# A change to a kernel

A Trainium2 kernel in raw Bass. Each change is traced through the code before it is run; then its result is given, and at the end why.

## The inputs

From the reference program:

~~~python
D_MODEL = 1024
BATCH = 1
SEQ = 256
DEPTH = 2
N_MIXERS = 2
N_META = 16
GDN_HEADS = 8
GDN_HEAD_DIM = 128
GDN_WIDTH = GDN_HEADS * GDN_HEAD_DIM
GDN_CONV = 4
CHUNK = 64
META_PAD = (-N_META) % CHUNK
SC_WIDTH = D_MODEL
SC_CONV = 3
D_FF = 2816
FFN_CONV = 3
N_LAYERS_A = (DEPTH + 1) // 2
N_LAYERS_B = DEPTH // 2
ALPHA = (2.0 * DEPTH) ** 0.25
BETA_INIT = (8.0 * DEPTH) ** -0.25
LN_EPS = 1e-5
RMS_EPS = 1e-6
L2_EPS = 1e-6
DEPTH_2 = 1
FOURIER_GROUPS = 4
FOURIER_WIDTH = D_MODEL // 2
FOURIER_GROUP_DIM = FOURIER_WIDTH // FOURIER_GROUPS
MLA_HEADS = 8
QK_NOPE_DIM = 64
QK_ROPE_DIM = 32
V_HEAD_DIM = (D_MODEL // 2) // MLA_HEADS
Q_LORA_RANK = 384
KV_LORA_RANK = 256
Q_BLOCK = 128
ROPE_THETA = 10000.0
NORM_EPS = 1e-6
N_ADA = 9
W_IN_COLS = FOURIER_WIDTH + Q_LORA_RANK + KV_LORA_RANK + QK_ROPE_DIM + 2 * D_MODEL
SPLIT_1 = FOURIER_WIDTH
SPLIT_2 = SPLIT_1 + Q_LORA_RANK
SPLIT_3 = SPLIT_2 + KV_LORA_RANK
SPLIT_4 = SPLIT_3 + QK_ROPE_DIM
_drawn_inputs = setup_inputs
def setup_inputs(seed=0):
    out = dict(first_inputs(seed))
    for name, value in second_inputs(seed + 1).items():
        if name != "x":
            out[name + "_2"] = value
    return out
def setup_inputs(seed=0):
    import zlib
    import numpy as np
    out = dict(_drawn_inputs(seed))
    spreads = {}
    factors = {'a_norm': 8.0,
     'ada_b_2': 4.644,
     'ffn1_norm_2': 8.0,
     'mix_norm_2': 8.0,
     'q_norm_2': 8.0,
     'w_q_up_2': 8.0,
     'kv_norm_2': 8.0,
     'w_kv_up_2': 4.573,
     'w_mla_out_2': 4.599,
     'ffn2_norm_2': 64.0,
     'final_norm_2': 8.847}
    for name, (base, spread) in spreads.items():
        noise = np.random.default_rng([zlib.crc32(name.encode()), seed]).standard_normal(out[name].shape)
        drawn = base * np.exp(spread * noise) if base else spread * noise
        out[name] = __import__('jax').numpy.asarray(drawn.astype(out[name].dtype))
    for name, factor in factors.items():
        out[name] = (out[name] * factor).astype(out[name].dtype)
    return out
~~~

## The kernel

This version passes the check below. Parts that the changes do not touch are left out, as marked.

~~~python
from contextlib import ExitStack
import numpy as np
import concourse.bass as bass
from concourse import mybir
F32 = mybir.dt.float32
F32R = mybir.dt.float32r
I32 = mybir.dt.int32
ALU = mybir.AluOpType
ACT = mybir.ActivationFunctionType
AX = mybir.AxisListType
P = 128
D = 1024
# ... lines 13 to 21 left out
NBLK = 2 * HEADS + 1
MB = NBLK - 1
GROUPS = [(0, 4), (4, 4), (8, 4), (12, 4), (16, 1)]
ALPHA = (2.0 * 2) ** 0.25
LN_EPS, RMS_EPS, L2_EPS, NORM_EPS = 1e-5, 1e-6, 1e-6, 1e-6
SM_SCALE = 96 ** -0.5
PI_IN = float(np.nextafter(np.float32(np.pi), np.float32(0)))
TWO_PI = (6.28125, 0.0019350051879882812, 3.019916050e-7)
LEVELS = 7
TOP, HALF = LEVELS - 1, P // 2
LOW, HIGH = slice(0, HALF), slice(HALF, P)
HALVES = (LOW, HIGH)
STEPS = [
    (0, 0), (0, 1), (0, 2), (0, 3), (1, 0), (1, 1), (0, 4), (1, 2), (1, 3), (2, 0), (2, 1), (1, 4), (2, 2), (2, 3), (3, 0), (3, 1),
    (2, 4), (3, 2), (3, 3), (4, 0), (4, 1), (3, 4), (4, 2), (4, 3), (5, 0), (5, 1), (5, 2), (5, 3), (6, 0), (6, 1), (6, 2), (6, 3),
]
# ... lines 38 to 44 stand in the diff
SILU_TABLE, SILU_V0, SILU_V1, SILU_Z, META_V0, META_S0, META_O0 = 8, 10, 12, 15, 24, 27, 29
EARLY_Z = 3
ROPE_AT = {13: 0, 14: 1, 15: 2, 17: 3, 19: 4, 20: 5, 22: 6, 23: 7, 24: 8, 25: 9, 27: 10}
WARM_UP = 10
AB = 32
LATE_SPLITS = {16: 0, 18: 1, 21: 2}
# ... lines 51 to 62 stand in the diff
N_F1 = 256
SLOTS = 4
SLOT_BLOCKS = FT // 2
U_V, U_Z = 2 * KT, 3 * KT
class Phase:
    def __init__(self, name, first, units, blocks):
        self.name, self.first, self.units, self.blocks = name, first, units, blocks
def plan():
    first, out = 0, []
# ... lines 72 to 76 left out
    ]:
        out.append(Phase(name, first, units, blocks))
# ... lines 79 to 103 left out
C_IDENT, C_MEAN, C_ONES, C_CAUSAL, C_CAUSAL_META, C_SAME_META, C_LEVEL = range(7)
C_PAIR, C_ONE, C_DIAG = C_LEVEL, C_LEVEL + 1, C_LEVEL + TOP
N_CONST = C_LEVEL + LEVELS
# ... lines 107 to 111 left out
V_ACONV = _place(24 * 4)
# ... lines 113 to 126 left out
def build(nc, io):
    ctx = ExitStack()
    with ctx:
        sem = lambda name: ctx.enter_context(nc.semaphore(name))
# ... lines 131 to 162 left out
        cm = new("cm", [P, N_CONST, P])
# ... lines 164 to 172 left out
        gt = new("gt", [P, NBLK, P])
        bn = new("bn", [P, NBLK, P])
        ex_at = spot[0]
        ex = new("ex", [P, NBLK, P])
        ca = new("ca", [P, NBLK, P])
        gu = new("gu", [P, NBLK, P])
# ... lines 179 to 182 left out
        ot = gt
# ... lines 184 to 220 left out
        ps = [ctx.enter_context(nc.psum_tensor(f"ps{i}", [P, 512], F32)) for i in range(8)]
        raw_loaded = [sem(f"raw_loaded{s}") for s in range(SLOTS)]
        hi_split = sem("hi_split")
        lo_split = sem("lo_split")
        unit_done = sem("unit_done")
        tiles_read = sem("tiles_read")
        ld_x, ld_small, ld_pos, ld_cm, ld_ada = [sem(f"ld_x{j}") for j in range(KT // 2)], sem("ld_small"), sem("ld_pos"), sem("ld_cm"), [sem("ld_ada0"), sem("ld_ada1")]
        ld_c = sem("ld_c")
        ada_done = sem("ada_done")
        rhs_hi, rhs_ready = sem("rhs_hi"), sem("rhs_ready")
        a_tap, a_conv, a_act = sem("a_tap"), sem("a_conv"), sem("a_act")
        f_tap, f_conv, f_gate, hid_hi, hid_ready = sem("f_tap"), sem("f_conv"), sem("f_gate"), sem("hid_hi"), sem("hid_ready")
        mean_mm, xc_ready, sq_ready, var_mm, y_ready, hf_ready = (sem(n) for n in ("mean_mm", "xc_ready", "sq_ready", "var_mm", "y_ready", "hf_ready"))
        sum_ready, guess_ready, eps_ready = sem("sum_ready"), sem("guess_ready"), sem("eps_ready")
        dve_step, act_step = sem("dve_step"), sem("act_step")
        out_done = sem("out_done")
        sums = sb[:, 1, :]
        v_ready, sq_sum, rest_col, rest_row, rstd_col, rstd_row = (sem(n) for n in ("v_ready", "sq_sum", "rest_col", "rest_row", "rstd_col", "rstd_row"))
        ident = cm[:, C_IDENT, :]
        ones = cm[:, C_ONES, :]
        def v1(i):
# ... lines 242 to 249 stand in the diff
        mods_ready, ls_sq, lat_mm, lat_y, lat_hi, lat_ready = (sem(n) for n in ("mods_ready", "ls_sq", "lat_mm", "lat_y", "lat_hi", "lat_ready"))
        four1, pf_ready, four2, f_hi, f_ready = (sem(n) for n in ("four1", "pf_ready", "four2", "f_hi", "f_ready"))
        q_mm, q_read, k_mm, k_read, v_mm, v_read = (sem(n) for n in ("q_mm", "q_read", "k_mm", "k_read", "v_mm", "v_read"))
        rope_ready, s_mm, m_ready2, p_exp, p_ready, t_mm, t_read, o_mm, o_hi, o_ready, gates_ready, lat_v, lat_guess, late_g, late_u = (sem(n) for n in ("rope_ready", "s_mm", "m_ready2", "p_exp", "p_ready", "t_mm", "t_read", "o_mm", "o_hi", "o_ready", "gates_ready", "lat_v", "lat_guess", "late_g", "late_u"))
        ld_dft, ang_ready, cs_ready, y_hi, y_lo = (sem(n) for n in ("ld_dft", "ang_ready", "cs_ready", "y_hi", "y_lo"))
        warm_ready = sem("warm_ready")
        c_ready, b_tap, lo_added = sem("c_ready"), sem("b_tap"), sem("lo_added")
# ... lines 257 to 265 left out
        def group(n, j):
            o = j * P if (j + 1) * P <= n else n - P
            return slice(o, o + P)
        def first_of(bank, g):
            return ps[bank][:, 0:g * P].rearrange("p (g n) -> p g n", n=P)[:, :, 0]
        R = slice(64, 96)
# ... lines 272 to 287 left out
        def gate_places(g):
            if g < WIDE_GATES:
                return ps[6][:, :], ps[7][:, :], ps[5][:, :]
            return ps[5][:, P:2 * P], ps[5][:, 2 * P:3 * P], ps[5][:, 0:P]
        def y_bank(j):
            return ps[5] if j > 1 and j % 2 else ps[2]
        rk, rq = small[:, 360:360 + NBLK], small[:, 360 + NBLK:360 + 2 * NBLK]
# ... lines 295 to 301 stand in the diff
            return small[:, i * NBLK:(i + 1) * NBLK]
        def split_hi(act, t, s, blocks):
            if not blocks:
                return
# ... lines 306 to 308 left out
            nc.scalar.activation(whi[:, s, 0:blocks * P], raw[:, s, 0:blocks * P], ACT.Copy).then_inc(hi_split, 1)
# ... lines 310 to 323 left out
        def bcast(row, n):
            return row.unsqueeze(1).to_broadcast([row.shape[0], n, row.shape[-1]])
# ... lines 326 to 336 left out
        def _(sp):
# ... lines 338 to 342 left out
            for p in PHASES:
                t0, n = p.first // SLOTS, p.units // SLOTS
                begin = 0
                if p.first == 0:
# ... lines 347 to 354 left out
                    sp.dma_start(cm[:], io["cm"]).then_inc(ld_cm, 16)
                    begin = 1
                with sp.Fori(begin, n) as i:
                    load(p, i + t0, i)
            for m in range(KT):
                sp.wait_ge(y_ready, Y_AT[7] + m + 1)
                sp.dma_start(io["out"][:, m, :], outb[:, m, :]).then_inc(out_done, 16)
# ... lines 362 to 374 stand in the diff
            for g in range(TOP_GROUPS):
                b0, n = GROUPS[g]
                pool.wait_ge(unfolded, g + 1)
                pool.wait_ge(mm_y, MERGE_AT[TOP, g] + 1)
                nc.gpsimd.memset(gu[HIGH, b0:b0 + n, LOW], 0.0).then_inc(gu_clear, 1)
# ... lines 380 to 391 left out
        def _(act):
            mine = Steps(act, act_step)
            def rhs_round(version, k, src, n):
                nc.scalar.activation(hhi[:, k, 0:n], src, ACT.Copy).then_inc(rhs_hi, 1)
# ... lines 396 to 411 left out
            def a_kvq(i, before=True):
                for s in range(SLOTS):
# ... lines 414 to 417 left out
                    nc.scalar.activation(tb[:, s % 2, :], ps[s][:, 0:TOK], ACT.Copy,
                                         scale=col(u * 4 + (V_ACONV + 3))).then_inc(a_tap, 1)
# ... lines 420 to 426 left out
            nc.scalar.activation(S_(4), S_(3), ACT.Exp, scale=-1.0).then_inc(g_act, 1)
            nc.scalar.activation(S_(5), S_(1), ACT.Exp, scale=-1.0).then_inc(g_act, 1)
# ... lines 429 to 443 left out
            def a_v(u):
                s = u % SLOTS
                act.wait_ge(unit_done, u + 1)
                nc.scalar.activation(tb[:, s % 2, :], ps[s][:, 0:TOK], ACT.Copy, scale=col(u * 4 + (V_ACONV + 3))).then_inc(a_tap, 1)
            def a_next_hi(u):
                split_hi(act, u // SLOTS + 1, u % SLOTS, KT)
            for u in range(U_V, U_Z - 2):
                a_v(u)
                a_next_hi(u)
# ... lines 453 to 467 stand in the diff
                nc.scalar.activation(gu[HIGH, b0:b0 + n, HIGH], gu[HIGH, b0:b0 + n, LOW], ACT.Copy).then_inc(unfolded, 1)
            def gate_exps(g):
                b0, n = GROUPS[g]
                act.wait_ge(d_diff, OPENS_AT[g] + 1)
                nc.scalar.activation(ex[:, b0:b0 + n, :], ex[:, b0:b0 + n, :], ACT.Exp).then_inc(d_exp, 1)
                nc.scalar.activation(gt[:, b0:b0 + n, :], ps[4][:, 0:n * P].rearrange("p (b t) -> p b t", t=P), ACT.Exp).then_inc(d_exp, 1)
            def gate_second(g):
                b0, n = GROUPS[g]
                act.wait_ge(mm_cb, OPENS_AT[g] + 1)
                for j in range(n):
                    last = nc.scalar.activation(ca[:, b0 + j, :], gate_places(g)[1][:, j * P:(j + 1) * P], ACT.Copy, scale=rk[:, b0 + j:b0 + j + 1])
                last.then_inc(kq_read, 1)
            def turned_rows(f):
                kind, g = ROWS[f]
                b0, n = GROUPS[g]
                act.wait_ge(mm_tr, f + 1)
                for j in range(n):
                    b = b0 + j
                    last = nc.scalar.activation(blocks_at(2, b, 1) if kind else ktm[:, b, :], ps[6][:, j * P:(j + 1) * P], ACT.Copy,
                                                scale=S_(2 if kind else 15)[:, b:b + 1])
                last.then_inc(tr_read, 1)
            def early_z(u):
                act.wait_ge(unit_done, u + 1)
                nc.scalar.activation(zs[:, u - U_Z, :], ps[u % SLOTS][:, 0:N_A], ACT.Copy).then_inc(tiles_read, 1)
# ... lines 492 to 495 left out
            def meta_values():
                act.wait_ge(mm_v0, 1)
                nc.scalar.activation(vn[:, 7, :], ps[4][:, 0:P], ACT.Copy).then_inc(v0_read, 1)
            def meta_state():
                for q in range(2):
                    act.wait_ge(mm_s0, q + 1)
                    nc.scalar.activation(st[:, 4 * q:4 * q + 4, :], ps[6 - 2 * q][:, :], ACT.Copy).then_inc(s_ready, 1)
            def meta_out():
# ... lines 504 to 513 stand in the diff
                    if j < 2:
                        a_next_hi(U_Z - 2 + j)
                    if j == 0:
                        act.wait_ge(a_act, U_Z - 2)
# ... lines 518 to 542 left out
            for c in range(2):
                a_z(U_Z + 2 * c + EARLY_Z)
                for q in range(2):
                    act.wait_ge(mm_vn, 2 * c + q + 1)
                    nc.scalar.activation(vn[:, 4 * q:4 * q + 4, :], ps[6 + q][:, :], ACT.Copy).then_inc(vn_ready, 1)
                a_z(U_Z + 2 * c + EARLY_Z + 1)
                if c:
                    act.wait_ge(o_read, 3)
                    nc.scalar.activation(ex[:, MB, :], ot[:, MB, :], ACT.Square)
                    nc.scalar.activation(ex[:, 0:MB:2, :], ot[:, 0:MB:2, :], ACT.Square).then_inc(sq_gdn, 1)
                for q in range(2):
                    act.wait_ge(mm_o, 2 * c + q + 1)
                    nc.scalar.activation(ot[:, 8 * q + c:8 * q + 8:2, :],
                                         ps[6 + q][:, :].rearrange("p (b t) -> p b t", t=P), ACT.Copy).then_inc(o_read, 1)
            act.wait_ge(o_read, 5)
            nc.scalar.activation(ex[:, HEADS + 1:MB:2, :], ot[:, HEADS + 1:MB:2, :], ACT.Square).then_inc(sq_gdn, 1)
            a_z(U_Z + 7)
            for h in range(HEADS):
                act.wait_ge(og_ready, h + 1)
                nc.scalar.activation(hhi[:, h, 0:N_A], ogb[:, h, :], ACT.Copy).then_inc(rhs_hi, 1)
            def act_hidden(name, n, taps=None):
                def body(t, i, blocks):
                    for p in range(2):
# ... lines 566 to 568 left out
                        if taps is not None:
                            c = j + CONV_AT[name]
                            nc.scalar.activation(tb[:, p, 0:n], ps[s0][:, 0:n], ACT.Copy, scale=col(j * 3 + taps)).then_inc(f_tap, 1)
# ... lines 572 to 579 left out
                        nc.scalar.activation(ahi[:, j, 0:n], ab[:, p, 0:n], ACT.Copy).then_inc(hid_hi, 1)
# ... lines 581 to 611 left out
            def act_norm(i, n, eps, shift, version=None):
# ... lines 613 to 629 left out
                if i < 4:
                    for m in range(KT):
                        act.wait_ge(y_ready, Y_AT[i] + m + 1)
                        if i == 3:
                            nc.scalar.activation(hhi[:, m, 0:n], xb[:, m, 0:n], ACT.Identity, bias=small[:, SHIFT_A + m:SHIFT_A + m + 1],
                                                 scale=a_of(0)(m)).then_inc(rhs_hi, 1)
# ... lines 636 to 647 left out
            def act_hidden_late(name, split_ahead=0):
                def body(t, i, blocks, split=0):
                    for p in range(2):
# ... lines 651 to 659 left out
                        nc.scalar.activation(ahi[:, j, 0:SEQ], ab[:, p, 0:SEQ], ACT.Copy).then_inc(hid_hi, 1)
# ... lines 661 to 682 left out
            def b_cx(t, i, blocks):
                for p in range(2):
                    act.wait_ge(unit_done, t * SLOTS + (2 * p + 1))
                    act.wait_ge(f_conv, (i * 2 + (p + CONV_AT["b_cx"])) * 2 - 2)
                    nc.scalar.activation(tb[:, p, 0:N_F0], ps[2 * p][:, 0:N_F0], ACT.Copy).then_inc(f_tap, 1)
                    split_hi(act, t + 1, 2 * p, blocks)
                    split_hi(act, t + 1, 2 * p + 1, blocks)
            def b_gate(t, i, blocks):
                for s in range(SLOTS):
                    split_hi(act, t + 1, s, blocks)
                    act.wait_ge(tiles_read, t * SLOTS + (SLOTS + s + 1))
                    nc.scalar.activation(ahi[:, i * SLOTS + s, 0:N_B], ab[:, s % 2, 0:N_B], ACT.Copy).then_inc(hid_hi, 1)
# ... lines 695 to 716 left out
            for u in range(X_GA):
                act.wait_ge(unit_done, MIX.first + u + 1)
                b_ = ps[u % SLOTS]
                if u == 0:
                    nc.scalar.activation(krot[64:96, :], b_[64:96, 0:SEQ], ACT.Copy).then_inc(tiles_read, 1)
                elif u < X_UF:
                    nc.scalar.activation(lat[:, u - X_LAT, :], b_[:, 0:SEQ], ACT.Copy).then_inc(tiles_read, 1)
                    act.wait_ge(tiles_read, SLOTS + MIX.first + u + 1)
                    nc.scalar.activation(lsq[:, u - X_LAT, :], lat[:, u - X_LAT, :], ACT.Square).then_inc(ls_sq, 1)
                else:
                    nc.scalar.activation(uf[:, u - X_UF, :], b_[:, 0:SEQ], ACT.Copy).then_inc(tiles_read, 1)
# ... lines 728 to 731 left out
            for j in range(5):
                act.wait_ge(lat_y, j + 1)
                nc.scalar.activation(lhi[:, j, :], lat[:, j, :], ACT.Copy, scale=col(V_QN + j)).then_inc(lat_hi, 1)
# ... lines 735 to 741 left out
            for j in range(4):
# ... lines 743 to 746 left out
                nc.scalar.activation(qt[0:96, 2 * j:2 * j + 2, :], ps[4 + j][0:96, :].rearrange("p (g n) -> p g n", n=SEQ), ACT.Copy).then_inc(q_read, 1)
            mix_splits(X_K, 3)
            for j in range(2):
# ... lines 750 to 753 left out
                nc.scalar.activation(vt[:, j, :], ps[4 + j][:, :], ACT.Copy).then_inc(v_read, 1)
# ... lines 755 to 757 left out
            for j in range(4):
                act.wait_ge(four1, j + 1)
                nc.scalar.activation(pf[:, j // 2, 2 * (j % 2):2 * (j % 2) + 2, :],
                                     ps[4 + j][:, :].rearrange("p (g n) -> p g n", n=SEQ), ACT.Copy).then_inc(pf_ready, 1)
            for u in range(X_GB + 2, X_GB + 4):
                gate_unit(u, u - X_GB + 4, ACT.Sigmoid)
            for g in range(4):
                act.wait_ge(four2, g + 1)
                nc.scalar.activation(fhi[:, g, :], ps[4 + g][:, 0:SEQ], ACT.Copy).then_inc(f_hi, 1)
            for u in range(X_GB + 4, X_GC):
                gate_unit(u, u - X_GB + 4, ACT.Sigmoid)
            for h in range(HEADS + 2):
                if h < HEADS:
# ... lines 771 to 773 left out
                    for c in range(2):
                        last = nc.scalar.activation(pr[:, h % 2, c, :], ps[4 + h % 2][:, c * SEQ:(c + 1) * SEQ], ACT.Exp,
                                                    scale=SM_SCALE, bias=small[:, 112 + 2 * h + c:113 + 2 * h + c],
# ... lines 777 to 782 left out
                if h >= 3 and h % 2:
                    p = (h - 3) // 2
                    act.wait_ge(o_mm, p + 1)
                    nc.scalar.activation(ohi[:, p, :], pair_bank(p)[:, 0:SEQ], ACT.Copy).then_inc(o_hi, 1)
                if 0 <= h - 1 < HEADS:
# ... lines 788 to 791 left out
                    nc.scalar.activation(pt[:, g % 2, :, :], ps[6 + g % 2][:, :].rearrange("p (c n) -> p c n", n=SEQ), ACT.Copy).then_inc(t_read, 1)
# ... lines 793 to 795 left out
            for u in range(X_MO, X_OUT):
# ... lines 797 to 799 left out
                nc.scalar.activation(yhi[:, m:m + 2, :], xb[:, m:m + 2, 0:SEQ], ACT.Copy).then_inc(y_hi, 1)
            nc.scalar.activation(hhi[:, :, SEQ:N_SH], shifts(2), ACT.Copy)
            for m in range(KT):
# ... lines 803 to 807 left out
                nc.scalar.activation(hhi[:, m, 0:SEQ], hf[:, m, 0:SEQ], ACT.Copy, scale=a_of(2)(m)).then_inc(rhs_hi, 1)
# ... lines 809 to 815 left out
        def _(dve):
# ... lines 817 to 938 left out
            def gate_diff(g):
                b0, n = GROUPS[g]
                dve.wait_ge(mm_gb if g < WIDE_GATES else mm_cb, OPENS_AT[g] + 1)
                for j in range(n):
                    last = nc.vector.scalar_tensor_tensor(ex[:, b0 + j, :], ps[4][:, j * P:(j + 1) * P], S_(7)[:, b0 + j:b0 + j + 1],
                                                          never[:, int(b0 == MB), :], ALU.subtract, ALU.min)
                last.then_inc(d_diff, 1)
            def gate_products(g):
                b0, n = GROUPS[g]
                of = lambda x: x[:, b0:b0 + n, :].rearrange("p b t -> p (b t)")
                kk, kq, scale = gate_places(g)
                dve.wait_ge(d_exp, 2 * OPENS_AT[g] + 1)
                dve.wait_ge(mm_cb, OPENS_AT[g] + 1)
                if g >= WIDE_GATES:
                    dve.wait_ge(kq_read, OPENS_AT[g] + 1)
                for j in range(n):
                    b, at_ = b0 + j, slice(j * P, (j + 1) * P)
                    last = nc.vector.scalar_tensor_tensor(bn[:, b, :], kk[:, at_], rk[:, b:b + 1], ex[:, b, :], ALU.mult, ALU.mult)
                step(last)
                nc.vector.tensor_tensor(of(bn), of(bn), scale, ALU.mult).then_inc(m_ready, 1)
            def first_inverse(g):
                b0, n = GROUPS[g]
                dve.wait_ge(m_ready, OPENS_AT[g] + 1)
                for half in HALVES:
# ... lines 963 to 979 stand in the diff
                dve.wait_ge(mm_y, j + 1)
                if l == TOP:
                    nc.vector.tensor_copy(gu[LOW, b0:b0 + n, HIGH], halves_at(y_bank(j), n, LOW)).then_inc(gu_ready, 1)
# ... lines 983 to 988 stand in the diff
                    add_y(step_at(j - 2))
                if l == 0:
                    gate_diff(g)
                if j == 2:
                    d_z(U_Z - 3)
                if j < 2:
                    conv(U_Z - 2 + j, (U_Z - 2 + j) % SLOTS)
                if step_at(j - 1)[0] == 0:
# ... lines 997 to 1003 stand in the diff
                if j in ROPE_AT:
                    if ROPE_AT[j] == 0:
                        dve.wait_ge(a_act, 3 * KT - 1)
# ... lines 1007 to 1032 left out
            nc.vector.tensor_tensor(ex[:, 1:HEADS:2, :], ot[:, 1:HEADS:2, :], ot[:, 1:HEADS:2, :], ALU.mult).then_inc(sq_dve, 1)
# ... lines 1034 to 1046 left out
            for g in (4, 0, 1, 2, 3):
                b0, n = GROUPS[g]
                dve.wait_ge(mm_gb, len(GROUPS) + (1 if g == 4 else g + 2))
                step(nc.vector.tensor_tensor(bn[:, b0:b0 + n, :], ot[:, b0:b0 + n, :],
                                             ps[[1, 4, 5, 6, 0][g]][:, 0:n * P].rearrange("p (b t) -> p b t", t=P), ALU.mult))
                if g == 4:
                    step(nc.vector.scalar_tensor_tensor(
                        ogb[:, :, 0:6], bn[:, MB, :].rearrange("p (h t) -> p h t", t=META)[:, :, META - 6:META],
                        col(V_ANORM), zs[:, :, 0:6], ALU.mult, ALU.mult))
                else:
                    for h in (2 * g, 2 * g + 1):
                        nc.vector.scalar_tensor_tensor(
                            ogb[:, h, 6:N_A].rearrange("p (c t) -> p c t", t=P), bn[:, 2 * h:2 * h + 2, :], col(V_ANORM),
# ... lines 1060 to 1489 left out
        def _(pe):
# ... lines 1491 to 1576 left out
            nc.tensor.matmul(ps[7][:, 64 + MB:64 + NBLK], cm[:, C_CAUSAL_META, :], g_[:, MB:NBLK], start=True, stop=True)
            nc.tensor.matmul(ps[7][:, 96:96 + MB], ones, g_[:, 0:MB], start=True, stop=True)
            nc.tensor.matmul(ps[7][:, 96 + MB:96 + NBLK], cm[:, C_SAME_META, :], g_[:, MB:NBLK], start=True, stop=True).then_inc(mm_cum, 1)
# ... lines 1580 to 1586 left out
            def token_sums(bank, x, g, r, start, stop):
                w = cm[:, C_ONE, HALF + 31 - r:HALF + 63 - r]
# ... lines 1589 to 1603 left out
            nc.tensor.transpose(ps[7][:, P:2 * P], norms[:, :], ident).then_inc(mm_norm, 1)
            for u in range(U_V + 4, U_Z - 1):
                one(u)
            def spread(bank, b0, n, which):
                for j in range(n):
                    last = nc.tensor.transpose(bank[:, j * P:(j + 1) * P], S_(which)[:, b0 + j:b0 + j + 1].to_broadcast([P, P]), ident)
                return last
            def gate_sums(g):
                i = OPENS_AT[g]
# ... lines 1613 to 1616 left out
                spread(ps[4], *GROUPS[g], 7).then_inc(mm_gb, 1)
            def gate_mm(g):
                i, (b0, n) = OPENS_AT[g], GROUPS[g]
                kk, kq, scale = gate_places(g)
                if i:
                    pe.wait_ge(m_ready, i)
                spread(scale, b0, n, 12)
                if i:
                    pe.wait_ge(kq_read, i)
                for j in range(n):
                    b, at_ = b0 + j, slice(j * P, (j + 1) * P)
                    nc.tensor.matmul(kk[:, at_], k_b(b), k_b(b), start=True, stop=True)
                    last = nc.tensor.matmul(kq[:, at_], k_b(b), q_b(b), start=True, stop=True)
                last.then_inc(mm_cb, 1)
            def turn_rows(f):
                kind, g = ROWS[f]
                b0, n = GROUPS[g]
                if f == 0:
                    pe.wait_ge(m_ready, WIDE_GATES)
                else:
                    pe.wait_ge(tr_read, f)
                if kind:
                    pe.wait_ge(a_act, 3 * KT)
# ... lines 1640 to 1665 stand in the diff
                    pe.wait_ge(gu_ready, j if j < 3 else j - 1)
                if j == 3:
                    pe.wait_ge(m_ready, len(GROUPS))
                    pe.wait_ge(kq_read, len(GROUPS))
                for b in range(b0, b0 + n):
                    to = slice((b - b0) * HALF, (b - b0 + 1) * HALF)
                    if l == TOP:
                        last = nc.tensor.matmul(y_bank(j)[LOW, to], ex[HIGH, b, LOW], gu[HIGH, b, LOW], start=True, stop=True)
                    else:
# ... lines 1675 to 1700 stand in the diff
                pe.wait_ge(tr_read, ROWS.index((1, 4)) + 1)
                for half in HALVES:
                    last = nc.tensor.matmul(ps[4][half, 0:P], gu[half, MB, LOW], v_b(MB)[half, :], start=True, stop=True)
                last.then_inc(mm_v0, 1)
            def meta_s0():
                pe.wait_ge(vm_ready, 1)
                pe.wait_ge(tr_read, len(ROWS_AT))
# ... lines 1708 to 1713 left out
            def ks_mm(c):
                if c == 0:
                    pe.wait_ge(o_read, 1)
                for q in range(2):
                    pe.wait_ge(s_ready, 2 * c + q + 1 if c else 2)
                    if c == 0 and q:
                        pe.wait_ge(gu_ready, len(MERGE_AT) - 1)
# ... lines 1721 to 1723 left out
                    last.then_inc(mm_ks, 1)
            for j in range(len(STEPS) + 2):
                l, g = step_at(j)
                if j == len(STEPS) + 1:
# ... lines 1728 to 1735 stand in the diff
                    gate_mm(g)
                    if j == 0:
                        one(U_Z - 1)
                    if j + 1 < WIDE_GATES:
# ... lines 1740 to 1742 left out
                elif l:
# ... lines 1744 to 1752 left out
            pe.wait_ge(tu_ready, len(TURNS))
            for c in range(2):
# ... lines 1755 to 1757 left out
                if c == 0:
                    pe.wait_ge(gu_ready, len(MERGE_AT))
                    pe.wait_ge(gu_clear, TOP_GROUPS)
                    pe.wait_ge(qg_ready, len(GROUPS))
                    pe.wait_ge(tr_read, len(ROWS_AT))
                for q in range(2):
                    pe.wait_ge(r_ready, 2 * c + q + 1)
                    pe.wait_ge(o_read, 1 if c == 0 else 1 + q + 1)
                    for j in range(4):
                        h = 4 * q + j
                        last = nc.tensor.matmul(ps[6 + q][:, j * P:(j + 1) * P], gu[:, 2 * h + c, :], rr[:, h, :], start=True, stop=True)
# ... lines 1769 to 1782 left out
            for parity in range(2):
# ... lines 1784 to 1787 left out
                for i, b in enumerate(range(parity, NBLK, 2)):
                    last = token_sums(5, ex[:, b, :], i % 4, 3 * parity + i // 4, parity == 0 and i < 4, parity == 1 and i >= 4)
            last.then_inc(mm_rows, 1)
            def o_norms(k):
                if k == 2:
                    pe.wait_ge(rows_read, 2)
                    nc.tensor.transpose(ps[5][:, P:2 * P], norms[:, :], ident).then_inc(mm_norm, 1)
# ... lines 1795 to 1797 left out
            for g in (4, 0, 1, 2, 3):
                spread(ps[[1, 4, 5, 6, 0][g]], *GROUPS[g], 12).then_inc(mm_gb, 1)
            def down(name, n, norm=None):
# ... lines 1801 to 1821 left out
                def half(t, s, also=None):
# ... lines 1823 to 1845 left out
            def pe_norm(i, n):
                if i in (4, 6):
                    pe.wait_ge(sum_ready, SUMS_AT[i] + KT)
                    nc.tensor.matmul(ps[5][:, 0:n], cm[:, C_MEAN, :], sums[:, 0:n], start=True, stop=True).then_inc(var_mm, 1)
# ... lines 1850 to 1868 left out
            def shift_mm(i, n):
                pe.wait_ge(sum_ready, SUMS_AT[i] + SHIFT_TILES)
                nc.tensor.matmul(ps[4][:, 0:n], cm[:, C_MEAN, :], sums[:, 0:n], start=True, stop=True).then_inc(mean_mm, 1)
# ... lines 1872 to 2018 left out
            def two_heads(p):
                pe.wait_ge(t_read, 2 * p + 2)
                pe.wait_ge(tiles_read, SLOTS + MIX.first + X_GC + 2 * p + 1)
                for kc in range(2):
                    for i in range(2):
                        last = nc.tensor.matmul(pair_bank(p)[HALVES[i], 0:SEQ], vt[:, kc, (2 * p + i) * 64:(2 * p + i + 1) * 64], pt[:, i, kc, :],
# ... lines 2025 to 2051 left out
            for u in range(X_MO, X_MO + 2):
                mix_blocks(u, out_place(u, ohi, olo), lambda: pe.wait_ge(tiles_read, MIX.first + u + 1), part=range(3))
            pe.wait_ge(o_ready, 4)
            for u in range(X_MO, X_MO + 2):
                mix_blocks(u, out_place(u, ohi, olo), part=range(3, KT))
            for u in range(X_MO + 2, X_OUT):
                mix_blocks(u, out_place(u, ohi, olo), lambda: pe.wait_ge(tiles_read, MIX.first + u + 1))
            for m, s in ((m, s) for m in range(KT // 2) for s in range(3)):
# ... lines 2060 to 2064 left out
                for k in (2 * m, 2 * m + 1):
                    w = slice(k * P, (k + 1) * P)
# ... lines 2067 to 2075 left out
def constants():
    i, j = np.arange(P)[:, None], np.arange(P)[None, :]
    same = i // META == j // META
    out = [i == j, np.full((P, P), 1.0 / D), np.ones((P, P)), i <= j, same & (i <= j), same]
# ... lines 2080 to 2086 stand in the diff
def blocks_of(w):
    k, n = w.shape
    return w.reshape(k // P, P, n // P, P).transpose(2, 1, 0, 3).reshape(n // P, P, k)
def pairs_of(a, b):
# ... lines 2091 to 2094 left out
def lay_out(a):
    f = {}
    x = np.concatenate([a["meta"], a["x"][0]], 0)
    f["x"] = x.T.reshape(KT, P, TOK).transpose(1, 0, 2)
# ... lines 2099 to 2114 left out
    f["ada_w"] = a["ada_w_2"][0].T.reshape(ADA_OPS, P, D)
# ... lines 2116 to 2123 left out
    vec[:, V_LN:V_LN + 64] = ln.reshape(8 * KT, P).T
# ... lines 2125 to 2130 left out
    vec[:, V_ADAB:V_ADAB + 72] = a["ada_b_2"][0].reshape(72, P).T
    norms = np.stack([a["ffn1_norm_2"][0], a["mix_norm_2"][0], a["ffn2_norm_2"][0], a["final_norm_2"]])
    vec[:, V_NORM:V_NORM + 32] = norms.reshape(32, P).T
    vec[:, V_QN:V_QN + 3] = a["q_norm_2"][0].reshape(3, P).T
    vec[:, V_KVN:V_KVN + 2] = a["kv_norm_2"][0].reshape(2, P).T
    f["vec"] = vec
    f["cm"] = constants()
    mixing_layout(a, f)
    return {k_: np.ascontiguousarray(v_) for k_, v_ in f.items()}
# ... lines 2140 to 2186 left out
~~~

## The check

Each version is built for the chip and then run in the instruction-level simulator with its race detector on. The run must end, and the outputs must be finite and agree with the reference within bounds. A version can fail by a data race, a semaphore race, a deadlock, NaN or inf, wrong values, a read of memory that it has not written, or a refusal by the build. The simulator fills memory that was never written with NaN and refuses most reads of bytes that still belong to an earlier tile.

## Change 1, to the kernel above

~~~diff
--- before.py
+++ after.py
@@ -38,7 +38,6 @@
 OPENS_AT = {g: i for i, (l, g) in enumerate(s for s in STEPS if s[0] == 0)}
 MERGE_AT = {m: i for i, m in enumerate(s for s in STEPS if s[0] > 0)}
 WIDE_GATES = 4
-AFTER_GATES = 5
 ROWS_AT = {7: 0, 9: 1, 11: 2, 13: 3, 14: 4, 16: 5, 18: 6, 19: 7, 22: 8, 24: 9}
 ROWS = [(0, g) for g in range(5)] + [(1, g) for g in (4, 0, 1, 2, 3)]
 TOP_GROUPS = 4
@@ -51,12 +50,19 @@
 def step_at(j):
     return STEPS[j] if 0 <= j < len(STEPS) else (None, None)
 def turns_of(j):
-    late = [step_at(j - 3)] if step_at(j - 3)[0] else []
-    first = [step_at(j - 2)] if step_at(j - 2)[0] == 0 else []
-    return [(l, g) for l, g in late + first if (l + 1, g) in MERGE_AT]
-TURNS = [m for j in range(len(STEPS) + 3) for m in turns_of(j)]
-TURN_AT = {m: i for i, m in enumerate(TURNS)}
-ONE_BANK_TURNS = sum(len(turns_of(j)) for j in range(AFTER_GATES))
+    l, g = step_at(j - 3)
+    return [g] if l == TOP - 1 else []
+TURNS = [g for j in range(len(STEPS) + 3) for g in turns_of(j)]
+TURN_AT = {g: i for i, g in enumerate(TURNS)}
+BLOCK_TURNS = [(l, g) for j in range(len(STEPS) + 2) for l, g in
+               ([step_at(j - 2)] if step_at(j - 2)[0] else []) + ([step_at(j - 1)] if step_at(j - 1)[0] == 0 else [])
+               if l < TOP - 1 and (l + 1, g) in MERGE_AT]
+BLOCK_TURN_AT = {m: i for i, m in enumerate(BLOCK_TURNS)}
+MERGES = [m for m in STEPS if m[0] > 0]
+FIRST_AT = {m: i for i, m in enumerate(m for m in MERGES if m[0] == 1)}
+COPIES_AT = {m: i for i, m in enumerate(m for m in MERGE_AT if m[0] > 1)}
+MASKS = [(l, g) for l, g in MERGE_AT if 1 < l < TOP]
+MASK_AT = {m: i for i, m in enumerate(MASKS)}
 N_A = 262
 N_F0 = 260
 N_B = 258
@@ -242,8 +248,9 @@
             return vec[:, i:i + 1] if isinstance(i, int) else vec[:, bass.ds(i, 1)]
         mm_ab, ab_ready, mm_gate, g_dve, g_act, gl_ready, mm_cum = (sem(n) for n in ("mm_ab", "ab_ready", "mm_gate", "g_dve", "g_act", "gl_ready", "mm_cum"))
         sq_gdn, mm_norm, cols_ready, d_diff, d_exp, m_ready = (sem(n) for n in ("sq_gdn", "mm_norm", "cols_ready", "d_diff", "d_exp", "m_ready"))
-        mm_gb, mm_cb, mm_tr, tr_read, mm_x, x_ready, mm_y, tu_ready, gu0_ready, qg_ready = (sem(n) for n in ("mm_gb", "mm_cb", "mm_tr", "tr_read", "mm_x", "x_ready", "mm_y", "tu_ready", "gu0_ready", "qg_ready"))
+        mm_gb, mm_cb, mm_tr, tr_read, mm_x, mm_y, tu_ready, gu0_ready, qg_ready = (sem(n) for n in ("mm_gb", "mm_cb", "mm_tr", "tr_read", "mm_x", "mm_y", "tu_ready", "gu0_ready", "qg_ready"))
         gu_ready, mm_turn, unfolded, gu_clear, ca_ready, kq_read = sem("gu_ready"), sem("mm_turn"), sem("unfolded"), sem("gu_clear"), sem("ca_ready"), sem("kq_read")
+        block_turned, x_copied, x_masked, l_masked = sem("block_turned"), sem("x_copied"), sem("x_masked"), sem("l_masked")
         mm_rows, rows_read, sq_dve = sem("mm_rows"), sem("rows_read"), sem("sq_dve")
         mm_v0, v0_read, vm_ready, mm_s0, mm_o0, s_ready = (sem(n) for n in ("mm_v0", "v0_read", "vm_ready", "mm_s0", "mm_o0", "s_ready"))
         mm_ks, r_ready, mm_vn, vn_ready, mm_ds, mm_o, o_read, og_ready = (sem(n) for n in ("mm_ks", "r_ready", "mm_vn", "vn_ready", "mm_ds", "mm_o", "o_read", "og_ready"))
@@ -295,7 +302,10 @@
         def pair_bank(p):
             return ps[2 * (p % 2)]
         def turn_bank(i):
-            return ps[7] if i >= ONE_BANK_TURNS and (i - ONE_BANK_TURNS) % 2 == 0 else ps[3]
+            return ps[7] if i % 2 else ps[3]
+        def masked(l, half, b0, n):
+            tile, side = {2: (ex, HIGH), 3: (gt, HIGH), 4: (gt, LOW), 5: (ex, HIGH)}[l]
+            return tile[half, b0:b0 + n, side]
         def halves_at(bank, n, part=slice(0, P)):
             return bank[part, 0:n * HALF].rearrange("p (b t) -> p b t", t=HALF)
         def S_(i):
@@ -362,13 +372,36 @@
             sp.wait_ge(out_done, 16 * KT)
         @block.gpsimd
         def _(pool):
-            for g, i in OPENS_AT.items():
+            def open_group(g):
                 b0, n = GROUPS[g]
+                i = OPENS_AT[g]
                 pool.wait_ge(kq_read, i + 1)
                 nc.gpsimd.tensor_tensor(ca[:, b0:b0 + n, :], ca[:, b0:b0 + n, :], ex[:, b0:b0 + n, :], ALU.mult).then_inc(ca_ready, 1)
                 pool.wait_ge(d_exp, 2 * i + 2)
                 q_ = blocks_at(1, b0, n)
                 nc.gpsimd.tensor_tensor(q_, q_, gt[:, b0:b0 + n, :].rearrange("p b t -> p (b t)"), ALU.mult).then_inc(qg_ready, 1)
+            def mask_level(m):
+                l, g = m
+                b0, n = GROUPS[g]
+                if l == 2:
+                    pool.wait_ge(m_ready, OPENS_AT[g] + 1)
+                    pool.wait_ge(qg_ready, max(OPENS_AT[g] + 1, WIDE_GATES))
+                if l == TOP - 1:
+                    pool.wait_ge(mm_x, MERGE_AT[2, g] + 1)
+                for i, half in enumerate(HALVES):
+                    if MASK_AT[m] or i:
+                        pool.wait_ge(l_masked, 2 * MASK_AT[m] + i)
+                    nc.gpsimd.tensor_tensor(masked(l, half, b0, n), bn[half, b0:b0 + n, half],
+                                            bcast(cm[half, C_LEVEL + l, HIGH], n), ALU.mult).then_inc(l_masked, 1)
+            for g in range(WIDE_GATES):
+                open_group(g)
+            for m in MASKS:
+                if m == (2, 2):
+                    pool.wait_ge(l_masked, 2 * MASK_AT[m])
+                    open_group(WIDE_GATES)
+                    pool.wait_ge(qg_ready, WIDE_GATES + 1)
+                mask_level(m)
+            pool.wait_ge(l_masked, 2 * len(MASKS))
             pool.wait_ge(v0_read, 1)
             nc.gpsimd.tensor_tensor(rr[:, :, :], vn[:, 7, :].unsqueeze(1).to_broadcast([P, HEADS, P]),
                                     vec[:, V_HEAD:V_HEAD + HEADS].unsqueeze(2).to_broadcast([P, HEADS, P]), ALU.mult).then_inc(vm_ready, 1)
@@ -453,15 +486,17 @@
                 a_silu(u, u % 2)
             a_v(U_Z - 2)
             mine(nc.scalar.activation(small[:, 312:313], S_(7)[:, 0:1], ACT.Exp))
-            def turned(m):
-                l, g = m
+            def turned(g):
                 b0, n = GROUPS[g]
-                i = TURN_AT[m]
-                if l == 0:
-                    act.wait_ge(qg_ready, OPENS_AT[g] + 1)
+                i = TURN_AT[g]
                 act.wait_ge(mm_turn, i + 1)
-                part = LOW if l == TOP - 1 else slice(0, P)
-                nc.scalar.activation(gt[part, b0:b0 + n, LOW], halves_at(turn_bank(i), n, part), ACT.Copy).then_inc(tu_ready, 1)
+                nc.scalar.activation(gt[LOW, b0:b0 + n, LOW], halves_at(turn_bank(i), n, LOW), ACT.Copy).then_inc(tu_ready, 1)
+            def copy_x(m):
+                (l, g), j = m, MERGE_AT[m]
+                b0, n = GROUPS[g]
+                part, sign = (HIGH, -1.0) if l == TOP else (slice(0, P), 1.0)
+                act.wait_ge(mm_x, j + 1)
+                nc.scalar.activation(ex[part, b0:b0 + n, LOW], halves_at(ps[j % 2], n, part), ACT.Copy, scale=sign).then_inc(x_copied, 1)
             def unfold(g):
                 b0, n = GROUPS[g]
                 act.wait_ge(gu_ready, MERGE_AT[TOP - 1, g] + 1)
@@ -504,10 +539,12 @@
                 act.wait_ge(mm_o0, 1)
                 nc.scalar.activation(ot[:, MB, :], ps[6][:, 0:P], ACT.Copy).then_inc(o_read, 1)
             for j in range(len(STEPS)):
-                for m in turns_of(j):
-                    turned(m)
-                    if m[0] == TOP - 1:
-                        unfold(m[1])
+                for g in turns_of(j):
+                    turned(g)
+                if STEPS[j] in COPIES_AT:
+                    copy_x(STEPS[j])
+                for g in turns_of(j):
+                    unfold(g)
                 if STEPS[j][0] == 0:
                     gate_exps(STEPS[j][1])
                     gate_second(STEPS[j][1])
@@ -963,17 +1000,18 @@
                     last = nc.vector.tensor_tensor(gu[half, b0:b0 + n, LOW], bn[half, b0:b0 + n, half], bcast(cm[half, C_PAIR, LOW], n), ALU.mult)
                 step(last)
                 nc.vector.tensor_tensor(gu[:, b0:b0 + n, LOW], gu[:, b0:b0 + n, LOW], bcast(cm[:, C_DIAG, LOW], n), ALU.add).then_inc(gu0_ready, 1)
+                dve.wait_ge(gu0_ready, OPENS_AT[g] + 1)
+                turn_blocks(g)
+            def turn_blocks(g):
+                b0, n = GROUPS[g]
+                nc.vector.transpose(gu[:, b0:b0 + n, HIGH], gu[:, b0:b0 + n, LOW]).then_inc(block_turned, 1)
             def mask_x(m):
                 (l, g), j = m, MERGE_AT[m]
                 b0, n = GROUPS[g]
                 dve.wait_ge(mm_x, j + 1)
-                if l == 1:
-                    dve.wait_ge(ca_ready, OPENS_AT[g] + 1)
-                if l == TOP:
-                    nc.vector.tensor_scalar(ex[HIGH, b0:b0 + n, LOW], halves_at(ps[j % 2], n, HIGH), -1.0, None, ALU.mult).then_inc(x_ready, 1)
-                else:
-                    nc.vector.tensor_tensor(ex[:, b0:b0 + n, LOW], halves_at(ps[j % 2], n),
-                                            bcast(cm[:, C_LEVEL + l, LOW], n), ALU.mult).then_inc(x_ready, 1)
+                dve.wait_ge(ca_ready, OPENS_AT[g] + 1)
+                nc.vector.tensor_tensor(ex[:, b0:b0 + n, LOW], halves_at(ps[j % 2], n),
+                                        bcast(cm[:, C_LEVEL + l, LOW], n), ALU.mult).then_inc(x_masked, 1)
             def add_y(m):
                 (l, g), j = m, MERGE_AT[m]
                 b0, n = GROUPS[g]
@@ -983,6 +1021,9 @@
                 else:
                     nc.vector.tensor_tensor(gu[:, b0:b0 + n, LOW], gu[:, b0:b0 + n, LOW],
                                             halves_at(y_bank(j), n), ALU.add).then_inc(gu_ready, 1)
+                if m in BLOCK_TURN_AT:
+                    dve.wait_ge(gu_ready, j + 1)
+                    turn_blocks(g)
             for j in range(len(STEPS) + 2):
                 l, g = step_at(j)
                 if step_at(j - 2)[0]:
@@ -997,7 +1038,7 @@
                     first_inverse(step_at(j - 1)[1])
                 if l == 0:
                     gate_products(g)
-                elif l:
+                elif l == 1:
                     mask_x((l, g))
                 if j == 2:
                     d_z(U_Z - 2)
@@ -1640,26 +1681,37 @@
                 for j in range(n):
                     last = nc.tensor.transpose(ps[6][:, j * P:(j + 1) * P], (v_b if kind else k_b)(b0 + j), ident)
                 last.then_inc(mm_tr, 1)
+            def x_taken(m):
+                if m[0] == 1:
+                    pe.wait_ge(x_masked, FIRST_AT[m] + 1)
+                else:
+                    pe.wait_ge(x_copied, COPIES_AT[m] + 1)
             def x_mm(m):
                 (l, g), j = m, MERGE_AT[m]
                 b0, n = GROUPS[g]
-                pe.wait_ge(tu_ready, TURN_AT[l - 1, g] + 1)
+                if l == TOP:
+                    pe.wait_ge(tu_ready, TURN_AT[g] + 1)
+                else:
+                    pe.wait_ge(block_turned, BLOCK_TURN_AT[l - 1, g] + 1)
+                if m in MASK_AT:
+                    pe.wait_ge(l_masked, 2 * MASK_AT[m] + 2)
                 if j > 1:
-                    pe.wait_ge(x_ready, j - 1)
+                    x_taken(MERGES[j - 2])
                 else:
                     pe.wait_ge(tiles_read, SLOTS + U_Z + j + 1)
                 for b in range(b0, b0 + n):
                     to = slice((b - b0) * HALF, (b - b0 + 1) * HALF)
                     if l == TOP:
                         last = nc.tensor.matmul(ps[j % 2][HIGH, to], bn[LOW, b, HIGH], gt[LOW, b, LOW], start=True, stop=True)
-                    else:
-                        for half in HALVES:
-                            last = nc.tensor.matmul(ps[j % 2][half, to], bn[half, b, half], gt[half, b, LOW], start=True, stop=True)
+                        continue
+                    for half in HALVES:
+                        low_left = masked(l, half, b, 1)[:, 0, :] if m in MASK_AT else bn[half, b, half]
+                        last = nc.tensor.matmul(ps[j % 2][half, to], low_left, gu[half, b, HIGH], start=True, stop=True)
                 last.then_inc(mm_x, 1)
             def y_mm(m):
                 (l, g), j = m, MERGE_AT[m]
                 b0, n = GROUPS[g]
-                pe.wait_ge(x_ready, j + 1)
+                x_taken(m)
                 if j == 0:
                     pe.wait_ge(tiles_read, SLOTS + U_Z + EARLY_Z)
                 else:
@@ -1675,26 +1727,18 @@
                         for half in HALVES:
                             last = nc.tensor.matmul(y_bank(j)[half, to], ex[half, b, LOW], gu[half, b, LOW], start=True, stop=True)
                 last.then_inc(mm_y, 1)
-            def turn(m):
-                (l, g), i = m, TURN_AT[m]
+            def turn(g):
+                i = TURN_AT[g]
                 b0, n = GROUPS[g]
-                if l == 0:
-                    pe.wait_ge(gu0_ready, OPENS_AT[g] + 1)
-                else:
-                    pe.wait_ge(gu_ready, MERGE_AT[m] + 1)
-                if i == ONE_BANK_TURNS:
+                pe.wait_ge(gu_ready, MERGE_AT[TOP - 1, g] + 1)
+                if i < 2:
                     pe.wait_ge(m_ready, WIDE_GATES)
                     pe.wait_ge(kq_read, WIDE_GATES)
-                free = i if i < ONE_BANK_TURNS else i - 1
-                if free > 0:
-                    pe.wait_ge(tu_ready, free)
+                else:
+                    pe.wait_ge(tu_ready, i - 1)
                 for b in range(b0, b0 + n):
                     to = slice((b - b0) * HALF, (b - b0 + 1) * HALF)
-                    if l == TOP - 1:
-                        last = nc.tensor.transpose(turn_bank(i)[LOW, to], gu[LOW, b, LOW], ident[LOW, LOW])
-                        continue
-                    for half in HALVES:
-                        last = nc.tensor.matmul(turn_bank(i)[half, to], gu[half, b, LOW], ident[half, half], start=True, stop=True)
+                    last = nc.tensor.transpose(turn_bank(i)[LOW, to], gu[LOW, b, LOW], ident[LOW, LOW])
                 last.then_inc(mm_turn, 1)
             def meta_v0():
                 pe.wait_ge(gu_ready, MERGE_AT[3, 4] + 1)
@@ -1728,8 +1772,8 @@
                     ks_mm(0)
                 if step_at(j - 2)[0]:
                     y_mm(step_at(j - 2))
-                for m in turns_of(j):
-                    turn(m)
+                for g in turns_of(j):
+                    turn(g)
                 if l == 0:
                     if j == 0 or j > WIDE_GATES:
                         gate_sums(g)
@@ -2080,7 +2124,10 @@
     i, j = i % HALF, np.where(j < HALF, j, P)
     out.append(-1.0 * ((i >> 1 == j >> 1) & (i < j)))
     for l in range(1, TOP):
-        out.append(-1.0 * ((i >> (l + 1) == j >> (l + 1)) & (i >> l & 1 == 1) & (j >> l & 1 == 0)))
+        level = -1.0 * ((i >> (l + 1) == j >> (l + 1)) & (i >> l & 1 == 1) & (j >> l & 1 == 0))
+        if l > 1:
+            level[:, HALF:] = np.tile(level[0:HALF, 0:HALF].T, (2, 1))
+        out.append(level)
     out[C_ONE][:, HALF + 31] = 1.0
     out.append((i == j) | (np.arange(P)[:, None] % AB == np.arange(P)[None, :] - HALF))
     return np.ascontiguousarray(np.stack(out, 1).astype(np.float32))
~~~

### Trace

**Step 1. Inventory, in diff order.**
- Tables: `AFTER_GATES` and `ONE_BANK_TURNS` go. `TURNS` now holds only groups whose step has level `TOP - 1 = 5`. New are `BLOCK_TURNS`, `BLOCK_TURN_AT`, `MERGES`, `FIRST_AT`, `COPIES_AT`, `MASKS` and `MASK_AT`.
- Semaphores: `x_ready` goes; `block_turned`, `x_copied`, `x_masked`, `l_masked` come.
- `turn_bank`: odd i gives `ps[7]`, even gives `ps[3]`. `masked` places masked `bn` in `ex` HIGH columns (levels 2, 5), `gt` HIGH (3) and `gt` LOW (4).
- GpSimd: `open_group`, then `mask_level` over `MASKS`.
- ScalarE: `turned(g)` for level 5 only; `copy_x` from `ps[j % 2]` to `ex` LOW; `unfold` moves after the copy.
- VectorE: `turn_blocks` transposes `gu` LOW into `gu` HIGH; `mask_x` only at level 1.
- TensorE: `x_taken`, `x_mm` from masked tiles and `gu` HIGH, shorter `turn`.
- Constants: HIGH columns of levels 2 to 5 receive the transposed mask.

**Step 2. The mask algebra.** Is masking before the product equal to masking after it? The old product is `bn^T gu^T = (gu bn)^T`, multiplied by the level mask (row bit set, column bit clear). At level l, `gu` is block diagonal in blocks of 2^l, so masking `gu bn` on one off-diagonal block equals `gu` times masked `bn`, with the mask transposed. `np.tile(level[0:HALF, 0:HALF].T, (2, 1))` is 128 x 64, and `cm[half, C_LEVEL + l, HIGH]` yields that transpose for either half. The -1 sits in the mask once, since `copy_x` uses sign 1.0 below `TOP`. At `TOP` the sign -1.0 replaces the old `tensor_scalar` by -1.0. The values agree.

**Step 3. Clobbered constants.** Could the new HIGH columns hurt `C_ONE`? `C_ONE` is `C_LEVEL + 1`, level 1, excluded by `if l > 1`; column 95 is still set afterwards. `C_DIAG` is `C_LEVEL + 6`, appended after the loop. Both are intact.

**Step 4. The 32 x 32 transpose.** The Trainium skill's VectorE page says its transpose handles independent 32 x 32 blocks, SBUF to SBUF. Is that enough? `BLOCK_TURNS` keeps `l < TOP - 1`, so levels 0 to 4; after level 4 the blocks are 32 wide. Off-diagonal 32-blocks of `gu` LOW are zero then: `C_PAIR` and `C_DIAG` set nothing there and each addend is block diagonal. After level 5 the block is 64 wide, and that is turned by TensorE. The boundary is exactly right. The operand is `[128, n, 64]` fp32, free size 64 or 256, a multiple of 32; no printed rule forbids the third dimension.

**Step 5. Count of `block_turned`.** VectorE at j does `add_y(step j-2)` first, then `first_inverse(step j-1)`. The list concatenates in that order. At j=1 it gives (0,0), index 0; at j=6, `add_y` (1,0); the last entry is (4,3), step 23, at j=25. (3,4) is absent because (4,4) is not in `MERGE_AT`, and `if m in BLOCK_TURN_AT` skips it too. `gu_ready, j + 1` waits on the increment just issued, so the transpose reads finished sums.

**Step 6. Reuse of `gu` HIGH.** Can a transpose overwrite bytes an earlier `x_mm` reads? `add_y` waits `mm_y, j + 1`, whose matmul follows `x_mm` of that level on TensorE, where the skill says matmuls complete in program order. `unfold` writes `gu[HIGH, .., HIGH]` after `gu_ready` for (5,g), hence after `x_mm` (5,g). The TOP `add_y` into `gu[LOW, .., HIGH]` is later still. Ordered.

**Step 7. The masked tiles.** `ex` HIGH at level 2: who still reads it? VectorE's product into `bn`, closed by `m_ready`; GpSimd's own `ca` product, earlier on the queue and covered by `qg_ready` at least 4. The level 5 overwrite waits `mm_x, MERGE_AT[2, g] + 1`, the last read of the level 2 copy. `gt` HIGH and LOW at levels 3 and 4 follow the `qg_ready` wait of the same group's level 2 mask. Later, `turned(g)` writes `gt[LOW, .., LOW]` after `mm_turn`, after `gu_ready` (5,g), after `x_mm` (4,g). The alias `ot = gt` writes block `MB` on `mm_o0`, beyond `x_mm` (3,4). Each GpSimd mask instruction after the first also waits `l_masked` of the mask instruction before it, and all its operands are in SBUF.

**Step 8. `l_masked` numbers.** `MASKS` starts (2,0), (2,1), (2,2): indices 0, 1, 2. `x_mm` (2,0) waits 2, and (2,1) waits 4. Before (2,2), GpSimd waits 4 and opens group 4, needing `kq_read` 5 and `d_exp` 10, both from ScalarE at j=6. (1,4) at j=11 needs `ca_ready` 5, which needs only masks (2,0) and (2,1), themselves needing `m_ready` 1 and 2 and `qg_ready` 4. No cycle. The last mask, (5,3), index 13, waits `mm_x` for (2,3); the closing wait is 28.

**Step 9. `ex` LOW and banks 0 and 1.** `copy_x` writes `ex` LOW after `mm_x` of its level; that `x_mm` waited on `block_turned` of the previous level (at `TOP` on `tu_ready`), which followed `mm_y`, the last reader. Level 1 keeps `ca_ready`. Bank `ps[j % 2]` is rewritten only after `x_taken(MERGES[j - 2])`, which selects `x_masked` or `x_copied`; both counters follow the step order of their single engine. With j=5, step 9's (2,0), the wait is for `MERGES[3]` = (1,3), `x_masked` 4. Correct.

**Step 10. Turn banks.** Turns are i=0..3 at j=27..30. `ps[3]` was last unit 23's slot, read by `conv` before `first_inverse` on VectorE, long before `gu_ready` (5,0). `ps[7]` held the wide gates' second product, closed by `kq_read, WIDE_GATES`. For i=2 and 3, `tu_ready, i - 1` frees the same-parity bank. The bank of `ks_mm(0)` is left out, but it comes at j=33, after `x_mm` (6,3) waited `tu_ready` 4.

**Step 11. Queue order across engines.** Could ScalarE's new `copy_x` block something TensorE needs? At j=27 TensorE does `y_mm` (5,1), `turn(0)`, then `x_mm` (5,3), which needs the copy of step 25; ScalarE does `turned(0)`, the copy of step 27, then `unfold(0)`. The smallest gap from a level to the next is four steps ((4,2) at 22, (5,2) at 26), while VectorE's sum is at +2. At j=13 VectorE waits `a_act` 23; `SILU_V0 = 10` suggests ScalarE supplies it at j=10, but that line is left out. GpSimd reaches `v0_read` without needing ScalarE beyond j=13. The printed lines show no cycle; the placement of row turns within a step is left out.

**Step 12. Weighing.** No fault was found. The riskiest new access is the level 5 mask written over level 2's in `ex` HIGH, closed by `pool.wait_ge(mm_x, MERGE_AT[2, g] + 1)`. What remains is the builder's acceptance of the three-dimensional transpose and hidden ordering in the ScalarE loop. The forecast is a pass.

Verdict before the run: it passes the check (chance of passing: 82 in 100).

### Result

The version failed with a data race.

~~~text
PsumBankConflict: PSUM bank conflict (core 0): PE WRITE(ps1) and the earlier Activation READ(ps1) both use PSUM bank 1, partitions 0-31, and nothing orders them: the earlier instruction is Activation instruction #221 and engine PE is only synchronized with Activation instructions through #220.
Prior Instruction I-1380 : ACT Activation wait:S[mm_x]>=22 out=[dt.float32@ex_71_set+1024:[[2176, 128], [128, 4], [1, 64]]] in=[dt.float32@ps1_set:[[512, 128], [1, 256]], 0, 1, 0] func=ActivationFunctionType.Copy  update:S[x_copied]++1
Current Instruction I-7319 :  PE Matmult wait:S[x_copied]>=13 out=[dt.float32@ps1_set:[[512, 64], [1, 64]]] in=[dt.float32@gu_73_set+64:[[2176, 64], [1, 64]], dt.float32@ex_71_set+64:[[2176, 64], [1, 64]]] start_tensor_calc=True stop_tensor_calc=True tile_size=(64, 64) tile_position=(0, 0) 
~~~

## Trying a fix

The message pairs ScalarE's `copy_x((5, 2))`, `mm_x` 22, with a matmul waiting `x_copied` 13 and reading block 0 of `gu` and `ex` HIGH columns into `ps1`. That is `x_mm((5, 0))`: merge 19, waiting for merge 17, (4,2). It should precede that copy, so it was issued again. TensorE's loop sets `l, g = step_at(j)`, then the changed line `for g in turns_of(j):` rebinds `g`. At j=27, step (5,3), `turns_of` gives [0], and the call, likely `x_mm((l, g))` in the left-out lines, takes group 0. Its wait reaches no copy past (4,2). Steps 28 to 30 would take groups 1 to 3 instead of 0 to 2. The repair must keep the step's group, hence a separate loop name. ScalarE's loops also bind `g`, but the printed code there takes its group from `STEPS[j]`.

~~~diff
--- before.py
+++ after.py
@@ -1773,6 +1773,6 @@
                 if step_at(j - 2)[0]:
                     y_mm(step_at(j - 2))
-                for g in turns_of(j):
-                    turn(g)
+                for turn_group in turns_of(j):
+                    turn(turn_group)
                 if l == 0:
                     if j == 0 or j > WIDE_GATES:
~~~

With `g` kept, step 27 issues `x_mm((5, 3))` into `ps[0]`, waiting for `x_copied` 16, and steps 28 to 30 issue (6,0), (6,1), (6,2), each behind its own turn and copy. No count or space changes. The run had stopped at step 27, so level 6, `unfold` and the later reuse of `gt` (by `turned` and as `ot`) have not yet been tried by it. Their printed waits look complete. A fault in left-out lines remains possible, yet a pass is likely. Chance of passing: 88 in 100.

The patched version passed the check.

The pass confirms the cause: the name alone was changed, no wait. The patch cures the fault, adds no order and gives up nothing of the change; the patched version was not run on a chip. The call under `elif l:` is left out and was inferred. One phrase of the forecast, "each behind its own turn and copy", is false for the copies: `x_mm((6, 0))` waits for the copy of (5,2), its bank's last reader. No other printed place needs mending.

## Why change 1 failed

By Python's scoping, a `for` target is an ordinary local name, so the inner loop leaves its last value in `g` for the rest of the trip. The old loop used `m`, which kept the step's group intact.

The Trainium skill's PSUM page says that a TensorE write and a ScalarE read in one bank and quadrant at the same time raise `PSUM_COLLISION`. Likely (not run), even lucky timing gives wrong values, since (5,3) and (6,0) never get their product.

The trace in hindsight. Step 11 states "`turn(0)`, then `x_mm` (5,3)". It assumed `g` still came from `step_at(j)`. Step 1 never listed the loop hunk with `for g in turns_of(j):`. That line stands between `l, g = step_at(j)` and the printed `gate_mm(g)`, so the rebinding was visible.

Steps 6 and 9 also relied on calls that do not occur as described: the trip j=27 issues (5,0) a second time, behind a wait that covers only its first use of the bank, and the trips j=28 to 31 issue (6,1), (6,2), (6,3), (6,3).

Two counts are false. In step 9, (2,0) is merge 4, so it waits for `MERGES[2]` = (1,2), `x_masked` 3. In step 8, `MASKS` has 18 entries: (5,3) is index 17 and the closing wait is 36, not 13 and 28. Neither error hides the fault, and the patched version passes with the code's own counts.

To carry over. When a diff renames a loop variable inside a larger loop body, check whether the new name is already bound there and read afterwards, and trace a trip where the inner list is not empty.
